# A change to a kernel

A Trainium2 kernel in Tile for eight cores. Each change is traced through the code before it is run; then its result is given, and at the end why.

## The inputs

From the reference program:

~~~python
D_MODEL = 2048
BATCH = 1
SEQ = 256
DEPTH = 1
CHUNK = 64
Q_BLOCK = 128
D_MIX = D_MODEL
A_HEADS = 8
A_DK = 64
A_DV = 2 * A_DK
A_WIDTH = A_HEADS * A_DV
B_HEADS = 4
B_WIDTH = D_MIX - A_WIDTH
B_DV = B_WIDTH // B_HEADS
B_DK = B_DV // 2
GATE_RANK = 16
GATE_TAU = 16.0
N_BUCKETS = 32
MAX_DISTANCE = 256
N_GROUPS = 4
EXPERTS_PER_GROUP = 8
N_EXPERTS = N_GROUPS * EXPERTS_PER_GROUP
TOP_K = 2
D_EXPERT = D_MODEL // 4
MOE_BLOCK = 128
EPS = 1e-6
NEG_INF = -1e30
SZ_QA = A_HEADS * 2 * A_DK
SZ_KA = A_HEADS * 2 * A_DK
SZ_VA = A_WIDTH
SZ_QB = B_HEADS * B_DK
SZ_KB = B_HEADS * B_DK
SZ_VB = B_WIDTH
SZ_RB = B_WIDTH
SZ_ZB = GATE_RANK
D_IN = SZ_QA + SZ_KA + SZ_VA + SZ_QB + SZ_KB + SZ_VB + SZ_RB + SZ_ZB
kernel_name = "hybrid_diffattn_gla_hmoe_block"
_drawn_inputs = setup_float32
def setup_float32(seed: int = 0) -> dict:
    key = jax.random.key(0)
    ks = jax.random.split(key, 26)
    f32 = jnp.float32
    nrm = lambda k, shape, s: jax.random.normal(k, shape, f32) * s
    gain = lambda k, shape: 1.0 + 0.05 * jax.random.normal(k, shape, f32)
    D, L = D_MODEL, DEPTH
    return {
        "x": nrm(ks[0], (BATCH, SEQ, D), 1.0),
        "c": nrm(ks[1], (BATCH, D), 1.0),
        "rel_bias": nrm(ks[2], (N_BUCKETS, A_HEADS), 0.5),
        "w_ada": nrm(ks[3], (L, D, 6 * D), 0.5 * D ** -0.5),
        "b_ada": nrm(ks[4], (L, 6 * D), 0.02),
        "g_pre_mix": gain(ks[5], (L, D)),
        "g_post_mix": gain(ks[6], (L, D)),
        "w_in": nrm(ks[7], (L, D, D_IN), D ** -0.5),
        "w_alpha": nrm(ks[8], (L, GATE_RANK, B_HEADS * B_DK), GATE_RANK ** -0.5),
        "b_alpha": nrm(ks[9], (L, B_HEADS * B_DK), 0.1),
        "lam_q1": nrm(ks[10], (L, A_DK), 0.1),
        "lam_k1": nrm(ks[11], (L, A_DK), 0.1),
        "lam_q2": nrm(ks[12], (L, A_DK), 0.1),
        "lam_k2": nrm(ks[13], (L, A_DK), 0.1),
        "g_sub_a": gain(ks[14], (L, A_DV)),
        "g_norm_b": gain(ks[15], (L, B_DV)),
        "w_out": nrm(ks[16], (L, D_MIX, D), D_MIX ** -0.5),
        "g_pre_ffn": gain(ks[17], (L, D)),
        "g_post_ffn": gain(ks[18], (L, D)),
        "w_router_g": nrm(ks[19], (L, D, N_GROUPS), D ** -0.5),
        "b_router_g": nrm(ks[20], (L, N_GROUPS), 0.01),
        "w_router_e": nrm(ks[21], (L, D, N_EXPERTS), D ** -0.5),
        "b_router_e": nrm(ks[22], (L, N_EXPERTS), 0.01),
        "w1": nrm(ks[23], (L, N_EXPERTS, D, D_EXPERT), D ** -0.5),
        "w3": nrm(ks[24], (L, N_EXPERTS, D, D_EXPERT), D ** -0.5),
        "w2": nrm(ks[25], (L, N_EXPERTS, D_EXPERT, D), D_EXPERT ** -0.5),
    }
def setup_float32(seed=0):
    import zlib
    import numpy as np
    out = dict(_drawn_inputs(seed))
    spreads = {}
    factors = {'lam_q1': 4.51, 'g_post_ffn': 3.868, 'b_router_g': 8.0, 'b_router_e': 3.975}
    for name, (base, spread) in spreads.items():
        noise = np.random.default_rng([zlib.crc32(name.encode()), seed]).standard_normal(out[name].shape)
        drawn = base * np.exp(spread * noise) if base else spread * noise
        out[name] = __import__('jax').numpy.asarray(drawn.astype(out[name].dtype))
    for name, factor in factors.items():
        out[name] = (out[name] * factor).astype(out[name].dtype)
    return out
def setup_inputs():
    return {k: jnp.asarray(v).astype(jnp.bfloat16) for k, v in setup_float32(0).items()}
~~~

## The kernel

This version passes the check below.

~~~python
import numpy as np
from concourse import mybir
import concourse.bass as bass
A = mybir.AluOpType
AF = mybir.ActivationFunctionType
AX = mybir.AxisListType
BF = mybir.dt.bfloat16
F16 = mybir.dt.float16
F32 = mybir.dt.float32
NP_BF = mybir.dt.np(mybir.dt.bfloat16) if hasattr(mybir.dt, "np") else None
G8 = [list(range(8))]
CAP = 64
NBIG = 8
EPS = 1e-6
def input_shard_spec():
    all8 = ("core_a", "core_b", "hbm")
    quad = ("core_b", "hbm")
    return {
        "w1": (None, all8, None, None),
        "w3": (None, all8, None, None),
        "w2": (None, all8, None, None),
        "w_out": (None, all8, None),
        "rel_bias": (None, quad),
        "w_alpha": (None, None, quad),
        "b_alpha": (None, quad),
    }
def _bucket(rel):
    nb, mx = 16, 8
    n = np.abs(rel)
    nf = np.maximum(n, 1).astype(np.float32)
    large = mx + (np.log(nf / np.float32(mx)) / np.float32(np.log(256 / mx)) * np.float32(nb - mx)).astype(np.int32)
    large = np.minimum(large, nb - 1)
    return np.where(rel > 0, nb, 0) + np.where(n < mx, n, large)
def _constants():
    p = np.arange(128)
    eye = np.eye(128, dtype=np.float32)
    upper = (p[:, None] < p[None, :]).astype(np.float32)
    ones = np.ones((128, 128), np.float32)
    same = (p[:, None] // 64) == (p[None, :] // 64)
    rev = ((p[:, None] > p[None, :]) & same).astype(np.float32) / 16.0
    ind = np.stack([(p // 64 == n).astype(np.float32) / 16.0 for n in range(2)], 1)
    c16 = np.concatenate([eye, upper, ones, rev, ind], 1).astype(np.float16)
    blk = (p[:, None] // 4 == p[None, :] // 4).astype(np.float32)
    iota = np.broadcast_to(np.arange(CAP, dtype=np.float32), (128, CAP))
    c32 = np.concatenate([eye, blk, iota], 1).astype(np.float32)
    u = np.arange(384) - 256
    oh = np.zeros((32, 384), np.float32)
    oh[_bucket(u), np.arange(384)] = 8.0
    flag = np.zeros((8, 128, 2), np.float32)
    flag[:4, :, 0] = 1.0
    flag[4:, :, 1] = 1.0
    return c16, c32, oh.astype(np.float16), flag
def kernel(tc, ins, outs):
    nc = tc.nc
    PE, V, S, Q, GP = nc.tensor, nc.vector, nc.scalar, nc.sync, nc.gpsimd
    c16n, c32n, ohn, flagn = _constants()
    c16d = nc.inline_tensor(c16n, name="c16d")
    c32d = nc.inline_tensor(c32n, name="c32d")
    ohd = nc.inline_tensor(ohn, name="ohd")
    flagd = nc.inline_tensor(flagn, name="flagd")
    biasd = nc.dram_tensor("bias_skew", [128 * 1024 + 1024], BF)
    S.preload_act_table_set("natural_log_exp_and_others")
    from contextlib import ExitStack
    with ExitStack() as es:
        pool = es.enter_context(tc.sbuf_pool(name="keep", bufs=1))
        big = es.enter_context(tc.sbuf_pool(name="big", bufs=NBIG))
        pp = es.enter_context(tc.psum_pool(name="pp", bufs=8))
        xhp = es.enter_context(tc.sbuf_pool(name="xhp", bufs=1))
        cur = [pool]
        early = ExitStack()
        late = ExitStack()
        epool = early.enter_context(tc.sbuf_pool(name="early", bufs=1))
        def K(name, shape, dt):
            return pool.tile(shape, dt, name=name)
        def T(name, shape, dt, tag=None, bufs=None):
            return cur[0].tile(shape, dt, name=name, tag=tag or name, bufs=bufs)
        cur[0] = epool
        def B(name, shape, dt=BF):
            return big.tile(shape, dt, name=name, tag="big")
        def P(name, shape, dt=F32):
            return pp.tile(shape, dt, name=name, tag="ps")
        xh = xhp.tile([128, 2, 4096], F16, name="xh", tag="xh")
        xs = xh[:, 1].bitcast(BF).rearrange("p (c f) -> p c f", c=2)
        Q.dma_start(out=xs, in_=ins["x"][0].rearrange("(c p) f -> p c f", p=128))
        c16 = K("c16", [128, 514], F16)
        S.dma_start(out=c16[:], in_=c16d[:])
        rows = T("rows", [95, 128], BF)
        rv = lambda nm: ins[nm][0].rearrange("(r f) -> r f", f=128)
        S.dma_start(out=rows[0:16, :], in_=rv("c"))
        S.dma_start(out=rows[16:32, :], in_=rv("g_pre_mix"))
        for i, nm in enumerate(("g_post_mix", "g_pre_ffn", "g_post_ffn")):
            S.dma_start(out=rows[32 + 16 * i : 48 + 16 * i, :], in_=rv(nm))
        S.dma_start(out=rows[80:81, :], in_=ins["g_sub_a"][:, :])
        S.dma_start(out=rows[81:83, :], in_=rv("g_norm_b"))
        relb = T("relb", [32, 2], BF)
        GP.dma_start(out=relb[:], in_=ins["rel_bias"][:, :])
        oh = T("oh", [32, 384], F16)
        GP.dma_start(out=oh[:], in_=ohd[:])
        pid = nc.sync.partition_id()
        isb = Q.snap(pid // 4)
        r4 = nc.s_assert_within(Q.snap(pid - isb * 4), 0, 3)
        stp = nc.s_assert_within(Q.snap((256 - isb * 128) * r4), 0, 768)
        off0 = nc.s_assert_within(Q.snap(stp + isb * 3072), 0, 3456)
        off1 = nc.s_assert_within(Q.snap(stp + 128 + isb * 3456), 128, 3968)
        off2 = nc.s_assert_within(Q.snap(1024 + r4 * 256 + isb * 3072), 1024, 4864)
        off3 = nc.s_assert_within(Q.snap(2048 + r4 * 256 + isb * 3072), 2048, 5888)
        hist = []
        def dep(i, on):
            tc.add_manual_dep(
                i.ins, on.ins.name,
                mybir.DependencyInfo(mybir.DependencyClass.Sync, mybir.DependencyReason.DATA),
                reason="throttle",
            )
        def wdma(out, in_):
            i = Q.dma_start(out=out, in_=in_)
            if len(hist) >= 2:
                dep(i, hist[-2])
            hist.append(i)
            return i
        wada = ins["w_ada"][0].rearrange("(k p) (j f) -> p k j f", p=128, j=6)
        wa1 = B("wa1", [128, 2, 16, 256])
        for j in range(2):
            wdma(wa1[:, j], wada[:, :, j, bass.ds(pid * 256, 256)])
        Q.dma_start(
            out=rows[83:95, :],
            in_=ins["b_ada"][0].rearrange("(j f) -> j f", j=6)[:, bass.ds(pid * 256, 256)].rearrange("j (b f) -> j b f", f=128),
        )
        flag = K("flag", [128, 2], F32)
        Q.dma_start(out=flag[:], in_=flagd[bass.ds(pid, 1)].rearrange("a p f -> (a p) f"))
        c32 = K("c32", [128, 256 + CAP], F32)
        S.dma_start(out=c32[:], in_=c32d[:])
        ident = c16[:, 0:128]
        upper = c16[:, 128:256]
        ones16 = c16[:, 256:384]
        revm = c16[:, 384:512]
        indm = c16[:, 512:514]
        ident32 = c32[:, 0:128]
        blk4 = c32[:, 128:256]
        iota = c32[:, 256 : 256 + CAP]
        w_in = ins["w_in"][0].rearrange("(k p) f -> p k f", p=128)
        wibt = B("wib", [128, 8192])
        wib = wibt[:, 0 : 16 * 272].rearrange("p (k f) -> p k f", k=16)
        wdma(wib[:, :, 256:272], w_in[:, :, 6144:6160])
        wdma(wib[:, :, 0:256], w_in[:, :, bass.ds(off3, 256)])
        idb = K("idb", [128, 128], BF)
        V.tensor_copy(idb[:], ident)
        psv = P("psv", [128, 95], BF)
        PE.transpose(psv[:, :], rows[:, :], idb[0:95, 0:95])
        vec = T("vec", [128, 95], F32)
        V.tensor_copy(vec[:], psv[:])
        cT, gpreT = vec[:, 0:16], vec[:, 16:32]
        gpmT, gpfT, gqfT = (vec[:, 32 + 16 * i : 48 + 16 * i] for i in range(3))
        bada1, bada2 = vec[:, 83:87], vec[:, 87:95]
        sg = T("sg", [128, 16], F32)
        V.tensor_scalar_max(sg[:], cT, -80.0)
        S.activation(sg[:], sg[:], AF.Exp, scale=-1.0)
        V.tensor_scalar_add(sg[:], sg[:], 1.0)
        V.reciprocal(sg[:], sg[:])
        sc = T("sc", [128, 16], F16)
        V.tensor_mul(sc[:], sg[:], cT)
        rexp = T("rexp", [32, 2, 128], F16)
        V.tensor_copy(rexp[:], relb[:].unsqueeze(2).to_broadcast([32, 2, 128]))
        bvs = T("bvs", [128, 2, 512], BF)
        GP.memset(bvs[:], 0.0)
        bt0 = T("bt0", [128, 2, 128], BF)
        bt1 = T("bt1", [128, 2, 256], BF)
        GP.memset(bt0[0:64, :, 64:128], -8e30)
        GP.memset(bt1[0:64, :, 192:256], -8e30)
        for h in range(2):
            pb = P("pb", [128, 512])
            PE.matmul(pb[:, 0:384], lhsT=rexp[:, h, :], rhs=oh[:], start=True, stop=True)
            V.tensor_copy(bvs[:, h, 0:384], pb[:, 0:384])
        GP.dma_start(out=biasd[0 : 128 * 1024].rearrange("(p f) -> p f", p=128), in_=bvs[:].rearrange("p a b -> p (a b)"))
        bsk = biasd[0 : 128 * 1023].rearrange("(p w) -> p w", w=1023)
        def bias_loads():
            for b, bt, nk in ((0, bt0, 128), (1, bt1, 256)):
                for q in range(2):
                    nq = nk - 64 * (1 - q)
                    o = 256 - 128 * b
                    src = biasd[o : o + 127 * 1023 + 512 + nk].unsqueeze(0)
                    src = bass.AP(biasd[:].tensor, o + q * 64 * 1023, [[1023, 64], [512, 2], [1, nq]])
                    GP.dma_start(out=bt[64 * q : 64 * q + 64, :, 0:nq], in_=src)
        st = T("st", [128, 2], F32)
        xn = xh[:, 0].rearrange("p (c f) -> p c f", c=2)
        for c in range(2):
            S.activation(xn[:, c, :], xs[:, c, :], AF.Square, accum_out=st[:, c : c + 1])
        def rstd(out, ss, n, name):
            V.tensor_scalar(out=out, in0=ss, scalar1=1.0 / n, scalar2=EPS, op0=A.mult, op1=A.add)
            S.activation(out, out, AF.Ln)
            S.activation(out, out, AF.Exp, scale=-0.5)
        rx = T("rx", [128, 2], F32)
        rstd(rx[:], st[:], 2048, "rx")
        for c in range(2):
            V.tensor_scalar(out=xn[:, c, :], in0=xs[:, c, :], scalar1=rx[:, c : c + 1], scalar2=None, op0=A.mult)
        pa = P("pa", [128, 4])
        for j in range(2):
            for b in range(2):
                for k in range(16):
                    PE.matmul(
                        pa[:, 2 * j + b : 2 * j + b + 1], lhsT=wa1[:, j, k, b * 128 : (b + 1) * 128],
                        rhs=sc[:, k : k + 1], start=k == 0, stop=k == 15,
                    )
        a1 = T("a1", [128, 4], F32)
        a1i = V.tensor_add(a1[:], pa[:], bada1)
        a1g = T("a1g", [128, 8, 4], F32)
        def exchange(stream, pairs, **kw):
            with tc.collective(
                replica_groups=G8, shared_outs=[sy for _, _, sy in pairs], sems=len(pairs), stream=stream
            ) as cc:
                incs = []
                for (o, i, sy), sem in zip(pairs, cc.sems):
                    incs.append(cc.remote_dma_broadcast_einops(o, i, remote_sem=sem, **kw))
                for (o, i, sy), sem, inc in zip(pairs, cc.sems, incs):
                    cc.wait_inc(sem, inc, acquire=[sy])
        exchange("s0", [(a1g[:], a1[:], a1g[:])], repeat="R p f -> S p R f")
        bias_loads()
        wia = B("wia", [128, 16, 512])
        i = wdma(wia[:, :, 256:512], w_in[:, :, bass.ds(off2, 256)])
        dep(i, a1i)
        wdma(wia[:, :, 0:128], w_in[:, :, bass.ds(off0, 128)])
        wdma(wia[:, :, 128:256], w_in[:, :, bass.ds(off1, 128)])
        wa2 = [B(f"wa2{i}", [128, 2, 16, 256]) for i in range(2)]
        for j in range(4):
            wdma(wa2[j // 2][:, j % 2], wada[:, :, 2 + j, bass.ds(pid * 256, 256)])
        wout = xh[:, 0].bitcast(BF).rearrange("p (c f) -> p c f", c=2)
        lamr = T("lamr", [128, 4, 64], BF)
        for i, nm in enumerate(("lam_q1", "lam_k1", "lam_q2", "lam_k2")):
            GP.dma_start(out=lamr[:, i, :], in_=ins[nm][0:1, :].broadcast_to([128, 64]))
        wal = T("wal", [17, 128], BF)
        GP.dma_start(out=wal[0:16, :], in_=ins["w_alpha"][0])
        GP.dma_start(out=wal[16:17, :], in_=ins["b_alpha"][:, :])
        w13 = []
        w2c = []
        def load_w13(e):
            r = []
            for nm in ("w1", "w3"):
                t = B(f"{nm}_{e}", [128, 16, 512])
                src = ins[nm][0, e].rearrange("(k p) f -> p k f", p=128)
                for h in range(2):
                    wdma(t[:, 8 * h : 8 * h + 8, :], src[:, 8 * h : 8 * h + 8, :])
                r.append(t)
            w13.append(r)
        def load_w2(n):
            t = B(f"w2_{n}", [128, 4, 4, 512])
            for e in range(4):
                src = ins["w2"][0, e].rearrange("(f p) d -> p f d", p=128)
                wdma(t[:, e], src[:, :, n * 512 : (n + 1) * 512])
            w2c.append(t)
        amul = T("amul", [128, 8, 2], F32)
        V.scalar_tensor_tensor(
            out=amul[:], in0=a1g[:, :, 2:4], scalar=1.0, in1=gpreT.rearrange("p (r b) -> p r b", b=2), op0=A.add, op1=A.mult
        )
        hT = xh[:, 1].rearrange("p (k t) -> p k t", k=16)
        for k4 in range(4):
            pt = P("pt", [128, 4, 256], F16)
            for i in range(4):
                k = 4 * k4 + i
                for c in range(2):
                    PE.transpose(pt[:, i, c * 128 : (c + 1) * 128], xn[:, c, k * 128 : (k + 1) * 128], ident)
            for i in range(4):
                k = 4 * k4 + i
                am, sh = amul[:, k // 2, k % 2 : k % 2 + 1], a1g[:, k // 2, k % 2 : k % 2 + 1]
                if k % 2 == 0:
                    V.tensor_scalar(out=hT[:, k, :], in0=pt[:, i, :], scalar1=am, scalar2=sh, op0=A.mult, op1=A.add)
                else:
                    S.activation(hT[:, k, :], pt[:, i, :], AF.Identity, scale=am, bias=sh)
        wdma(wout, ins["w_out"][0].rearrange("(c p) f -> p c f", p=128))
        xo = K("xo", [128, 4, 128], BF)
        xsrc = ins["x"][0].rearrange("(c s j) (n t f) -> c t s j n f", c=2, s=8, n=4, t=4)
        for c in range(2):
            for t in range(4):
                Q.dma_start(
                    out=xo[4 * c + t :: 8, :, :],
                    in_=xsrc[c, t, bass.ds(pid, 1)].rearrange("a j n f -> (a j) n f"),
                )
        for e in range(4):
            load_w13(e)
        for n in range(4):
            load_w2(n)
        qkT = T("qkT", [128, 4, 256], F16)
        kvb = T("kvb", [128, 2, 384], F16)
        vA = T("vA", [128, 2, 256], F16)
        z16 = T("z16", [128, 2, 16], F16)
        zT = T("zT", [32, 256], F16)
        GP.memset(zT[:], 1.0)
        sr = T("sr", [128, 2, 256], F32)
        for c in range(2):
            ps = P("psb", [128, 272])
            for k in range(16):
                PE.matmul(ps[:], lhsT=hT[:, k, c * 128 : (c + 1) * 128], rhs=wib[:, k, :], start=k == 0, stop=k == 15)
            V.tensor_copy(z16[:, c, :], ps[:, 256:272])
            V.tensor_copy(vA[:, c, :], ps[:, 0:256])
        pzt = P("pzt", [16, 2, 128], F16)
        def proj(b):
            ps = P("ps", [128, 256])
            for k in range(16):
                PE.matmul(ps[:], lhsT=wia[:, k, b * 128 : (b + 1) * 128], rhs=hT[:, k, :], start=k == 0, stop=k == 15)
            (V.tensor_copy if b % 2 else S.copy)(qkT[:, b, :], ps[:])
        proj(2)
        for c in range(2):
            PE.transpose(pzt[:, c, :], z16[:, c, :], ident)
        V.tensor_copy(zT[0:16, :], pzt[:].rearrange("p c f -> p (c f)"))
        pal = P("pal", [128, 2, 128])
        for c in range(2):
            PE.matmul(pal[:, c, :], lhsT=zT[0:17, c * 128 : (c + 1) * 128], rhs=wal[:], start=True, stop=True)
        proj(3)
        na = T("na", [128, 2, 128], F32)
        S.activation(na[:], pal[:], AF.Abs)
        S.activation(na[:], na[:], AF.Exp, scale=-1.0)
        S.activation(na[:], na[:], AF.Ln, bias=1.0)
        la = T("la", [128, 2, 128], F16)
        V.scalar_tensor_tensor(out=la[:], in0=pal[:], scalar=0.0, in1=na[:], op0=A.min, op1=A.subtract)
        prv = P("prv", [128, 2, 128])
        PE.matmul(prv[:], lhsT=revm, rhs=la[:], start=True, stop=True)
        ptt = P("ptt", [128, 4])
        for c in range(2):
            PE.matmul(ptt[:, 2 * c : 2 * c + 2], lhsT=la[:, c, :], rhs=indm, start=True, stop=True)
        proj(0)
        er = T("er", [128, 2, 128], F32)
        S.activation(er[:], prv[:], AF.Exp)
        dec = T("dec", [128, 4], F32)
        S.activation(dec[:], ptt[:], AF.Exp)
        proj(1)
        pkv_ = P("pkvT", [128, 2, 3, 128], F16)
        for b in (2, 3, 1):
            for c in range(2):
                PE.transpose(pkv_[:, c, b - 1, :], qkT[:, b, c * 128 : (c + 1) * 128], ident)
        kd = T("kd", [128, 2, 128], F16)
        V.tensor_copy(kvb[:, 0].rearrange("p (b f) -> p b f", b=3), pkv_[:, 0])
        S.copy(kvb[:, 1].rearrange("p (b f) -> p b f", b=3), pkv_[:, 1])
        V.tensor_mul(kd[:], kvb[:, :, 0:128], er[:])
        lt = T("lt", [128, 2, 64], F32)
        GP.tensor_tensor(out=lt[:], in0=lamr[:, 0::2, :], in1=lamr[:, 1::2, :], op=A.mult)
        ld = T("ld", [128, 2], F32)
        V.tensor_reduce(ld[:], lt[:], AX.X, A.add)
        S.activation(ld[:], ld[:], AF.Exp)
        nlam = T("nlam", [128, 1], F32)
        GP.tensor_scalar(out=nlam[:], in0=ld[:, 1:2], scalar1=ld[:, 0:1], scalar2=-0.2, op0=A.subtract, op1=A.add)
        gsel = T("gsel", [128, 2], F32)
        ga = T("ga", [128, 1], F32)
        GP.tensor_scalar(out=ga[:], in0=vec[:, 80:81], scalar1=flag[:, 0:1], scalar2=0.8, op0=A.mult, op1=A.mult)
        GP.tensor_scalar(out=gsel[:], in0=vec[:, 81:83], scalar1=flag[:, 1:2], scalar2=ga[:, 0:1], op0=A.mult, op1=A.add)
        mx = T("mx", [128, 2, 2, 2], F32)
        sm = T("sm", [128, 2, 2, 2], F32)
        pe_ = {}
        def scores(b, m):
            bt, nk = ((bt0, 128), (bt1, 256))[b]
            ps = P("pss", [128, 2, nk])
            for j in range(2):
                PE.matmul(ps[:, j, :], lhsT=ident, rhs=bt[:, j, :], start=True, stop=False)
                PE.matmul(
                    ps[:, j, :], lhsT=qkT[64 * m : 64 * m + 64, j, b * 128 : (b + 1) * 128],
                    rhs=qkT[64 * m : 64 * m + 64, 2 + j, 0:nk], start=False, stop=True,
                )
            V.tensor_reduce(mx[:, m, b, :], ps[:], AX.X, A.max)
            V.tensor_scalar(out=mx[:, m, b, :], in0=mx[:, m, b, :], scalar1=-0.125, scalar2=None, op0=A.mult)
            pr = T(f"pr{m}{b}", [128, 2, nk], F16)
            for j in range(2):
                S.activation(
                    pr[:, j, :], ps[:, j, :], AF.Exp, scale=0.125, bias=mx[:, m, b, j : j + 1],
                    accum_out=sm[:, m, b, j : j + 1],
                )
            pe_[m, b] = pr
        kv = []
        for h in range(2):
            ps = P("pkv", [128, 2, 256])
            for c in range(2):
                PE.matmul(
                    ps[:, c, :], lhsT=kd[64 * h : 64 * h + 64, c, :], rhs=kvb[64 * h : 64 * h + 64, c, 128:384],
                    start=True, stop=True,
                )
            kv.append(ps)
        stt = T("stt", [128, 4, 256], F32)
        s16 = T("s16", [128, 4, 256], F16)
        oB = []
        def state(n):
            c, h = n // 2, n % 2
            if n == 0:
                V.tensor_copy(stt[:, 0, :], kv[0][:, 0, :])
            else:
                V.scalar_tensor_tensor(
                    out=stt[:, n, :], in0=stt[:, n - 1, :], scalar=dec[:, n : n + 1], in1=kv[h][:, c, :], op0=A.mult, op1=A.add
                )
            GP.tensor_scalar(out=s16[:, n, :], in0=stt[:, n, :], scalar1=128.0 ** -0.5, scalar2=None, op0=A.mult)
        for n, (b, m) in enumerate(((1, 0), (1, 1), (0, 0), (0, 1))):
            scores(b, m)
            state(n)
        srf = sr[:].rearrange("p c f -> p (c f)")
        vf = vA[:].rearrange("p c f -> p (c f)")
        S.activation(srf, vf, AF.Exp, scale=-1.0)
        V.tensor_scalar_min(srf, srf, 2.0 ** 60)
        S.activation(srf, srf, AF.Ln, bias=1.0)
        S.activation(srf, srf, AF.Exp, scale=-1.0)
        GP.tensor_tensor(out=srf, in0=srf, in1=vf, op=A.mult)
        rc = T("rc", [128, 2, 2, 2], F32)
        V.reciprocal(rc[:].rearrange("p a b c -> p (a b c)"), sm[:].rearrange("p a b c -> p (a b c)"))
        V.tensor_scalar(
            out=rc[:, 1].rearrange("p b c -> p (b c)"), in0=rc[:, 1].rearrange("p b c -> p (b c)"),
            scalar1=nlam[:, 0:1], scalar2=None, op0=A.mult,
        )
        pdt = P("pdt", [128, 2, 3, 128], F16)
        for b, nk in ((1, 256), (0, 128)):
            for j in range(2):
                t = T(f"t{b}{j}", [128, nk], F16)
                V.tensor_scalar(out=t[:], in0=pe_[1, b][:, j, :], scalar1=rc[:, 1, b, j : j + 1], scalar2=None, op0=A.mult)
                pd = T(f"pd{b}{j}", [128, nk], F16)
                V.scalar_tensor_tensor(
                    out=pd[:], in0=pe_[0, b][:, j, :], scalar=rc[:, 0, b, j : j + 1], in1=t[:], op0=A.mult, op1=A.add
                )
                for k in range(b + 1):
                    PE.transpose(pdt[:, j, b + k, :], pd[:, k * 128 : (k + 1) * 128], ident)
        for c in range(2):
            po = P("poB", [128, 256])
            for h in range(2):
                n = 2 * c + h
                PE.matmul(
                    po[64 * h : 64 * h + 64, :], lhsT=qkT[:, 0, n * 64 : n * 64 + 64], rhs=s16[:, n, :], start=True, stop=True
                )
            oB.append(po)
        pdT = T("pdT", [128, 2, 3, 128], F16)
        for j in range(2):
            (V.tensor_copy if j else S.copy)(pdT[:, j], pdt[:, j])
        ssq = T("ssq", [128, 2, 3], F32)
        junk = T("junk", [128, 256], F16)
        for c in range(2):
            S.activation(junk[:], oB[c][:], AF.Square, accum_out=ssq[:, c, 2:3])
        oA = []
        for b in range(2):
            ps = P("poA", [128, 256])
            for j in range(2):
                for k in range(b + 1):
                    PE.matmul(
                        ps[:, j * 128 : (j + 1) * 128], lhsT=pdT[:, j, b + k, :],
                        rhs=vA[:, k, j * 128 : (j + 1) * 128], start=k == 0, stop=k == b,
                    )
            oA.append(ps)
        for c in range(2):
            for j in range(2):
                S.activation(junk[:, 0:128], oA[c][:, j * 128 : (j + 1) * 128], AF.Square, accum_out=ssq[:, c, j : j + 1])
        pa2 = P("pa2", [128, 8])
        for j in range(4):
            for b in range(2):
                for k in range(16):
                    PE.matmul(
                        pa2[:, 2 * j + b : 2 * j + b + 1], lhsT=wa2[j // 2][:, j % 2, k, b * 128 : (b + 1) * 128],
                        rhs=sc[:, k : k + 1], start=k == 0, stop=k == 15,
                    )
        rs = T("rs", [128, 2, 3], F32)
        V.tensor_scalar(out=rs[:, :, 0:2], in0=ssq[:, :, 0:2], scalar1=1.0 / 128, scalar2=EPS, op0=A.mult, op1=A.add)
        V.tensor_scalar(out=rs[:, :, 2:3], in0=ssq[:, :, 2:3], scalar1=1.0 / 256, scalar2=EPS, op0=A.mult, op1=A.add)
        rsf = rs[:].rearrange("p a b -> p (a b)")
        S.activation(rsf, rsf, AF.Ln)
        S.activation(rsf, rsf, AF.Exp, scale=-0.5)
        V.tensor_scalar(out=rs[:, :, 0:2], in0=rs[:, :, 0:2], scalar1=flag[:, 0:1], scalar2=None, op0=A.mult)
        V.tensor_scalar(out=rs[:, :, 2:3], in0=rs[:, :, 2:3], scalar1=flag[:, 1:2], scalar2=None, op0=A.mult)
        pmx = P("pmx", [128, 2, 2, 128], F16)
        for c in range(2):
            tb = T(f"tb{c}", [128, 256], F32)
            V.scalar_tensor_tensor(out=tb[:], in0=oB[c][:], scalar=rs[:, c, 2:3], in1=sr[:, c, :], op0=A.mult, op1=A.mult)
            om = T(f"om{c}", [128, 256], F16)
            for j in range(2):
                V.scalar_tensor_tensor(
                    out=om[:, j * 128 : (j + 1) * 128], in0=oA[c][:, j * 128 : (j + 1) * 128], scalar=rs[:, c, j : j + 1],
                    in1=tb[:, j * 128 : (j + 1) * 128], op0=A.mult, op1=A.add,
                )
                PE.transpose(pmx[:, j, c, :], om[:, j * 128 : (j + 1) * 128], ident)
        mixT = K("mixT", [128, 2, 256], F16)
        for j in range(2):
            V.tensor_scalar(
                out=mixT[:, j, :], in0=pmx[:, j].rearrange("p c f -> p (c f)"), scalar1=gsel[:, j : j + 1], scalar2=None, op0=A.mult
            )
        a2 = T("a2", [128, 8], F32)
        V.tensor_add(a2[:], pa2[:], bada2)
        a2g = T("a2g", [128, 8, 8], F32)
        exchange("s1", [(a2g[:], a2[:], a2g[:])], repeat="R p f -> S p R f")
        wr = K("wr", [128, 16, 36], F32)
        wrb = T("wrb", [128, 16, 36], BF)
        GP.dma_start(out=wrb[:, :, 0:4], in_=ins["w_router_g"][0].rearrange("(k p) e -> p k e", p=128))
        GP.dma_start(out=wrb[:, :, 4:36], in_=ins["w_router_e"][0].rearrange("(k p) e -> p k e", p=128))
        brr = K("brr", [32, 36], BF)
        GP.dma_start(out=brr[:, 0:4], in_=ins["b_router_g"][0:1, :].broadcast_to([32, 4]))
        GP.dma_start(out=brr[:, 4:36], in_=ins["b_router_e"][0:1, :].broadcast_to([32, 32]))
        GP.tensor_copy(wr[:], wrb[:])
        def modulation():
            av = a2g[:].rearrange("p r (j b) -> p j r b", j=4)
            gt = T("gt", [128, 4, 16], F32)
            g16 = lambda t: t.rearrange("p (r b) -> p r b", b=2)
            gtr = gt[:].rearrange("p v (r b) -> p v r b", b=2)
            V.tensor_mul(gtr[:, 0], av[:, 0], g16(gpmT))
            V.tensor_copy(gtr[:, 1], av[:, 1])
            V.scalar_tensor_tensor(out=gtr[:, 2], in0=av[:, 2], scalar=1.0, in1=g16(gpfT), op0=A.add, op1=A.mult)
            V.tensor_mul(gtr[:, 3], av[:, 3], g16(gqfT))
            hi = T("hi", [128, 4, 16], F16)
            lo = T("lo", [128, 4, 16], F16)
            V.tensor_copy(hi[:], gt[:])
            V.tensor_tensor(out=lo[:], in0=gt[:], in1=hi[:], op=A.subtract)
            wide = []
            for part, eng in ((hi, GP), (lo, V)):
                t = T("wide", [128, 16, 32, 4], F16, tag=f"wide{len(wide)}")
                eng.tensor_copy(t[:], part[:].rearrange("p v (n t) -> p (v n) t", t=4).unsqueeze(2).to_broadcast([128, 16, 32, 4]))
                wide.append(t)
            res = []
            for v, nm in enumerate(("g1", "shf", "g2", "g3")):
                ps = P("pgx", [128, 4, 128])
                for n in range(4):
                    for i, part in enumerate(wide):
                        lt_ = part[:, 4 * v + n].rearrange("p a b -> p (a b)")
                        PE.matmul(ps[:, n, :], lhsT=lt_, rhs=ident, start=i == 0, stop=i == 1)
                t = K(nm, [128, 4, 128], F32)
                (V.tensor_copy if v % 2 else S.copy)(t[:], ps[:])
                res.append(t)
            return res
        g1, shf, g2, g3 = modulation()
        early.close()
        cur[0] = late.enter_context(tc.sbuf_pool(name="late", bufs=1, reuse_waits="tile"))
        yo, rsv = [], []
        for n in range(4):
            yt = T(f"yo{n}", [128, 2, 512], F16)
            for c in range(2):
                ps = P("pyo", [128, 512])
                for b in range(2):
                    PE.matmul(
                        ps[:], lhsT=mixT[:, b, c * 128 : (c + 1) * 128], rhs=wout[:, b, n * 512 : (n + 1) * 512],
                        start=b == 0, stop=b == 1,
                    )
                (V.tensor_copy if c else S.copy)(yt[:, c, :], ps[:])
            yo.append(yt)
            rsv.append(T(f"rsv{n}", [128, 8, 128], F16))
        def scatter_reduce(stream, srcs, dsts):
            pairs = []
            for s_, d_ in zip(srcs, dsts):
                o = d_[:].rearrange_multi_partition("(j c t) r f -> j c t r f", j=16, c=2, t=4)
                pairs.append((o, s_[:].rearrange("p c (t f) -> p c t f", t=4), o.to_physical()))
            exchange(stream, pairs, rearrange="R (S j) c t f -> S j c t R f")
        scatter_reduce("s0", yo, rsv)
        y1 = P("y1", [128, 4, 128])
        for n in range(4):
            for r in range(8):
                PE.matmul(y1[:, n, :], lhsT=ident, rhs=rsv[n][:, r, :], start=r == 0, stop=r == 7)
        sq5 = T("sq5", [128, 512], F16)
        def group_rstd(out, src, name):
            ss = T(name + "s", [128, 1], F32)
            S.activation(sq5[:], src, AF.Square, accum_out=ss[:])
            ps = P("pgr", [128, 1])
            PE.matmul(ps[:], lhsT=blk4, rhs=ss[:], start=True, stop=True)
            rstd(out, ps[:], 2048, name)
        fl = lambda t: t.rearrange("p n f -> p (n f)")
        r1 = T("r1", [128, 1], F32)
        group_rstd(r1[:], fl(y1[:]), "r1")
        x2 = T("x2", [128, 4, 128], F32)
        V.scalar_tensor_tensor(out=fl(x2[:]), in0=fl(y1[:]), scalar=r1[:, 0:1], in1=fl(g1[:]), op0=A.mult, op1=A.mult)
        V.tensor_add(fl(x2[:]), fl(x2[:]), fl(xo[:]))
        r2 = T("r2", [128, 1], F32)
        group_rstd(r2[:], fl(x2[:]), "r2")
        h2 = T("h2", [128, 4, 128], F32)
        V.scalar_tensor_tensor(out=fl(h2[:]), in0=fl(x2[:]), scalar=r2[:, 0:1], in1=fl(g2[:]), op0=A.mult, op1=A.mult)
        V.tensor_add(h2[:], h2[:], shf[:])
        h16, hg = [], []
        for n in range(4):
            t = T(f"h16{n}", [128, 128], F16)
            GP.tensor_copy(t[:], h2[:, n, :])
            h16.append(t)
            hg.append(T(f"hg{n}", [128, 2, 512], F16, tag=f"hg{n}"))
        def gather(stream, srcs, dsts):
            pairs = []
            for s_, d_ in zip(srcs, dsts):
                i = s_[:].rearrange_multi_partition("(j c t) f -> j c t f", j=16, c=2, t=4)
                o = d_[:].rearrange("p c (t f) -> p c t f", t=4)
                pairs.append((o, i, d_[:].rearrange("p c f -> p (c f)")))
            exchange(stream, pairs, repeat="R j c t f -> S (R j) c t f")
        ph = P("ph", [128, 4, 128])
        for n in range(4):
            PE.transpose(ph[:, n, :], h2[:, n, :], ident32)
        h2T = T("h2T", [128, 4, 128], F32)
        V.tensor_copy(h2T[:, 0:2, :], ph[:, 0:2, :])
        S.copy(h2T[:, 2:4, :], ph[:, 2:4, :])
        pl = P("pl", [32, 36])
        for n in range(4):
            for t in range(4):
                PE.matmul(
                    pl[:], lhsT=h2T[:, n, t::4], rhs=wr[:, 4 * n + t, :], start=n + t == 0, stop=n + t == 6
                )
        lg = T("lg", [32, 36], F32)
        V.tensor_add(lg[:], pl[:], brr[:])
        gm = T("gm", [32, 8], F32)
        V.tensor_reduce(gm[:, 0:1], lg[:, 0:4], AX.X, A.max)
        V.tensor_scalar(out=gm[:, 1:2], in0=gm[:, 0:1], scalar1=-1.0, scalar2=None, op0=A.mult)
        ge = T("ge", [32, 4], F32)
        S.activation(ge[:], lg[:, 0:4], AF.Exp, bias=gm[:, 1:2], accum_out=gm[:, 2:3])
        gs = T("gs", [32, 4], F32)
        V.tensor_scalar(out=gs[:], in0=lg[:, 0:4], scalar1=gm[:, 0:1], scalar2=None, op0=A.is_ge)
        V.tensor_scalar(out=gs[:], in0=gs[:], scalar1=1e30, scalar2=-1e30, op0=A.mult, op1=A.add)
        em = T("em", [32, 4, 8], F32)
        V.tensor_tensor(
            out=em[:], in0=lg[:, 4:36].rearrange("p (g e) -> p g e", g=4), in1=gs[:].unsqueeze(2).to_broadcast([32, 4, 8]), op=A.add
        )
        emf = em[:].rearrange("p g e -> p (g e)")
        t8 = T("t8", [32, 8], F32)
        V.max(t8[:], emf)
        V.tensor_scalar(out=gm[:, 3:4], in0=t8[:, 0:1], scalar1=-1.0, scalar2=None, op0=A.mult)
        ex = T("ex", [32, 32], F32)
        S.activation(ex[:], emf, AF.Exp, bias=gm[:, 3:4])
        S.activation(gm[:, 4:5], t8[:, 1:2], AF.Exp, bias=gm[:, 3:4])
        V.tensor_scalar(out=gm[:, 5:6], in0=gm[:, 4:5], scalar1=1.0, scalar2=gm[:, 2:3], op0=A.add, op1=A.mult)
        V.reciprocal(gm[:, 6:7], gm[:, 5:6])
        cw = T("cw", [32, 32], F32)
        V.scalar_tensor_tensor(out=cw[:], in0=emf, scalar=t8[:, 1:2], in1=ex[:], op0=A.is_ge, op1=A.mult)
        V.tensor_scalar(out=cw[:], in0=cw[:], scalar1=gm[:, 6:7], scalar2=None, op0=A.mult)
        gather("s0", h16, hg)
        cwl = T("cwl", [128, 2, 4], F32)
        ci = cw[:].rearrange_multi_partition("(j c) e -> j c e", j=16, c=2)
        exchange("s1", [(cwl[:], ci, cwl[:])], rearrange="R j c (S e) -> S (R j) c e")
        mk = T("mk", [128, 2, 4], F16)
        V.tensor_scalar(out=mk[:], in0=cwl[:], scalar1=0.0, scalar2=None, op0=A.is_gt)
        mk32 = T("mk32", [128, 2, 4], F32)
        V.tensor_scalar(out=mk32[:], in0=cwl[:], scalar1=0.0, scalar2=None, op0=A.is_gt)
        ppos = P("ppos", [128, 2, 4])
        PE.matmul(ppos[:, 0, :], lhsT=upper, rhs=mk[:, 0, :], start=True, stop=True)
        PE.matmul(ppos[:, 1, :], lhsT=ones16, rhs=mk[:, 0, :], start=True, stop=False)
        PE.matmul(ppos[:, 1, :], lhsT=upper, rhs=mk[:, 1, :], start=False, stop=True)
        pos = T("pos", [128, 2, 4], F32)
        V.tensor_copy(pos[:], ppos[:])
        sg_ = T("sgt", [128, 2, 4, CAP], F16)
        sw = T("sw", [128, 2, 4, CAP], F16)
        for c in range(2):
            for e in range(4):
                V.tensor_scalar(
                    out=sg_[:, c, e, :], in0=iota, scalar1=pos[:, c, e : e + 1], scalar2=mk32[:, c, e : e + 1],
                    op0=A.is_equal, op1=A.mult,
                )
        for c in range(2):
            for e in range(4):
                GP.tensor_scalar(
                    out=sw[:, c, e, :], in0=sg_[:, c, e, :], scalar1=cwl[:, c, e : e + 1], scalar2=None, op0=A.mult,
                )
        pst = P("pst", [128, 2, 2, 128], F16)
        for c in range(2):
            for pr in range(2):
                PE.transpose(pst[:, pr, c, :], sw[:, c, 2 * pr : 2 * pr + 2, :].rearrange("p a b -> p (a b)"), ident)
        swT = T("swT", [128, 2, 2, 128], F16)
        V.tensor_copy(swT[:], pst[:])
        hTg = hT
        for k2 in range(8):
            ps = P("phg", [128, 2, 256])
            for i in range(2):
                k = 2 * k2 + i
                n, t = k // 4, k % 4
                for c in range(2):
                    PE.matmul(
                        ps[:, i, :], lhsT=hg[n][:, c, t * 128 : (t + 1) * 128],
                        rhs=sg_[:, c].rearrange("p a b -> p (a b)"), start=c == 0, stop=c == 1,
                    )
            (V.tensor_copy if k2 % 2 else S.copy)(hTg[:, 2 * k2 : 2 * k2 + 2, :], ps[:])
        hid = []
        for e in range(4):
            pab = []
            for i in range(2):
                ps = P("pab", [128, 4, CAP])
                for f in range(4):
                    for k in range(16):
                        PE.matmul(
                            ps[:, f, :], lhsT=w13[e][i][:, k, f * 128 : (f + 1) * 128],
                            rhs=hTg[:, k, e * CAP : (e + 1) * CAP], start=k == 0, stop=k == 15,
                        )
                pab.append(ps)
            sl = T(f"sl{e}", [128, 4, CAP], F32, tag="sl", bufs=2)
            S.activation(sl[:], pab[0][:], AF.Silu)
            hd = T(f"hid{e}", [128, 4, CAP], F16)
            V.tensor_mul(hd[:], sl[:], pab[1][:])
            hid.append(hd)
        y2o, rs2 = [], []
        for n in range(4):
            ycs = []
            for pr in range(2):
                ps = P("pyc", [128, 512])
                for f in range(4):
                    for i in range(2):
                        PE.matmul(
                            ps[64 * i : 64 * i + 64, :], lhsT=hid[2 * pr + i][:, f, :], rhs=w2c[n][:, 2 * pr + i, f, :],
                            start=f == 0, stop=f == 3,
                        )
                t = T(f"yc{n}{pr}", [128, 512], F16, tag=f"yc{pr}", bufs=2)
                (V.tensor_copy if pr else S.copy)(t[:], ps[:])
                ycs.append(t)
            yt = yo[n]
            for c in range(2):
                ps = P("pys", [128, 512])
                for pr in range(2):
                    PE.matmul(ps[:], lhsT=swT[:, pr, c, :], rhs=ycs[pr][:], start=pr == 0, stop=pr == 1)
                (V.tensor_copy if c else S.copy)(yt[:, c, :], ps[:])
            y2o.append(yt)
            rs2.append(rsv[n])
        scatter_reduce("s2", y2o, rs2)
        y2 = P("y2", [128, 4, 128])
        for n in range(4):
            for r in range(8):
                PE.matmul(y2[:, n, :], lhsT=ident, rhs=rs2[n][:, r, :], start=r == 0, stop=r == 7)
        r3 = T("r3", [128, 1], F32)
        group_rstd(r3[:], fl(y2[:]), "r3")
        fo, of = [], []
        for n in range(4):
            t = T(f"ft{n}", [128, 128], F32, tag="ft", bufs=2)
            V.scalar_tensor_tensor(out=t[:], in0=y2[:, n, :], scalar=r3[:, 0:1], in1=g3[:, n, :], op0=A.mult, op1=A.mult)
            o = T(f"fo{n}", [128, 128], BF)
            V.tensor_add(o[:], t[:], x2[:, n, :])
            fo.append(o)
            of.append(T(f"of{n}", [128, 2, 512], BF, tag=f"hg{n}"))
        gather("s3", fo, of)
        od = outs[0][0].rearrange("(c p) f -> p c f", p=128)
        for n in range(4):
            Q.dma_start(out=od[:, :, n * 512 : (n + 1) * 512], in_=of[n][:])
        late.close()
~~~

## The check

Each version is built for the chip and then run in the instruction-level simulator with its race detector on. The run must end, and the outputs must be finite and agree with the reference within bounds. A version can fail by a data race, a semaphore race, a deadlock, NaN or inf, wrong values, a read of memory that it has not written, or a refusal by the build. The simulator fills memory that was never written with NaN and refuses most reads of bytes that still belong to an earlier tile. Tile gives a tile its slot at its first write; tiles of one tag take their slots in the order in which the code first writes them, while other ready work may be reordered; a deadlock over slots is found when the kernel is built.

## Change 1, to the kernel above

~~~diff
--- before.py
+++ after.py
@@ -111,22 +111,23 @@
                 mybir.DependencyInfo(mybir.DependencyClass.Sync, mybir.DependencyReason.DATA),
                 reason="throttle",
             )
-        def wdma(out, in_):
+        def wdma(out, in_, small=False):
             i = Q.dma_start(out=out, in_=in_)
-            if len(hist) >= 2:
-                dep(i, hist[-2])
+            back = 3 if small else 2
+            if len(hist) >= back:
+                dep(i, hist[-back])
             hist.append(i)
             return i
-        wada = ins["w_ada"][0].rearrange("(k p) (j f) -> p k j f", p=128, j=6)
-        wa1 = B("wa1", [128, 2, 16, 256])
-        for j in range(2):
-            wdma(wa1[:, j], wada[:, :, j, bass.ds(pid * 256, 256)])
         Q.dma_start(
             out=rows[83:95, :],
             in_=ins["b_ada"][0].rearrange("(j f) -> j f", j=6)[:, bass.ds(pid * 256, 256)].rearrange("j (b f) -> j b f", f=128),
         )
         flag = K("flag", [128, 2], F32)
         Q.dma_start(out=flag[:], in_=flagd[bass.ds(pid, 1)].rearrange("a p f -> (a p) f"))
+        wada = ins["w_ada"][0].rearrange("(k p) (j f) -> p k j f", p=128, j=6)
+        wa1 = B("wa1", [128, 2, 16, 256])
+        for j in range(2):
+            wdma(wa1[:, j], wada[:, :, j, bass.ds(pid * 256, 256)])
         c32 = K("c32", [128, 256 + CAP], F32)
         S.dma_start(out=c32[:], in_=c32d[:])
         ident = c16[:, 0:128]
@@ -146,7 +147,7 @@
         V.tensor_copy(idb[:], ident)
         psv = P("psv", [128, 95], BF)
         PE.transpose(psv[:, :], rows[:, :], idb[0:95, 0:95])
-        vec = T("vec", [128, 95], F32)
+        vec = K("vec", [128, 95], F32)
         V.tensor_copy(vec[:], psv[:])
         cT, gpreT = vec[:, 0:16], vec[:, 16:32]
         gpmT, gpfT, gqfT = (vec[:, 32 + 16 * i : 48 + 16 * i] for i in range(3))
@@ -244,7 +245,7 @@
             t = B(f"w2_{n}", [128, 4, 4, 512])
             for e in range(4):
                 src = ins["w2"][0, e].rearrange("(f p) d -> p f d", p=128)
-                wdma(t[:, e], src[:, :, n * 512 : (n + 1) * 512])
+                wdma(t[:, e], src[:, :, n * 512 : (n + 1) * 512], n > 0 or e > 1)
             w2c.append(t)
         amul = T("amul", [128, 8, 2], F32)
         V.scalar_tensor_tensor(
@@ -260,7 +261,7 @@
             for i in range(4):
                 k = 4 * k4 + i
                 am, sh = amul[:, k // 2, k % 2 : k % 2 + 1], a1g[:, k // 2, k % 2 : k % 2 + 1]
-                if k % 2 == 0:
+                if k % 8 not in (1, 4, 6):
                     V.tensor_scalar(out=hT[:, k, :], in0=pt[:, i, :], scalar1=am, scalar2=sh, op0=A.mult, op1=A.add)
                 else:
                     S.activation(hT[:, k, :], pt[:, i, :], AF.Identity, scale=am, bias=sh)
@@ -361,6 +362,14 @@
                     accum_out=sm[:, m, b, j : j + 1],
                 )
             pe_[m, b] = pr
+        pa2 = P("pa2", [128, 8])
+        def ada2(j):
+            for b in range(2):
+                for k in range(16):
+                    PE.matmul(
+                        pa2[:, 2 * j + b : 2 * j + b + 1], lhsT=wa2[j // 2][:, j % 2, k, b * 128 : (b + 1) * 128],
+                        rhs=sc[:, k : k + 1], start=k == 0, stop=k == 15,
+                    )
         kv = []
         for h in range(2):
             ps = P("pkv", [128, 2, 256])
@@ -385,6 +394,8 @@
         for n, (b, m) in enumerate(((1, 0), (1, 1), (0, 0), (0, 1))):
             scores(b, m)
             state(n)
+            if n % 2:
+                ada2(n // 2)
         srf = sr[:].rearrange("p c f -> p (c f)")
         vf = vA[:].rearrange("p c f -> p (c f)")
         S.activation(srf, vf, AF.Exp, scale=-1.0)
@@ -417,6 +428,7 @@
                     po[64 * h : 64 * h + 64, :], lhsT=qkT[:, 0, n * 64 : n * 64 + 64], rhs=s16[:, n, :], start=True, stop=True
                 )
             oB.append(po)
+        ada2(2)
         pdT = T("pdT", [128, 2, 3, 128], F16)
         for j in range(2):
             (V.tensor_copy if j else S.copy)(pdT[:, j], pdt[:, j])
@@ -434,17 +446,14 @@
                         rhs=vA[:, k, j * 128 : (j + 1) * 128], start=k == 0, stop=k == b,
                     )
             oA.append(ps)
+        ada2(3)
         for c in range(2):
             for j in range(2):
                 S.activation(junk[:, 0:128], oA[c][:, j * 128 : (j + 1) * 128], AF.Square, accum_out=ssq[:, c, j : j + 1])
-        pa2 = P("pa2", [128, 8])
-        for j in range(4):
-            for b in range(2):
-                for k in range(16):
-                    PE.matmul(
-                        pa2[:, 2 * j + b : 2 * j + b + 1], lhsT=wa2[j // 2][:, j % 2, k, b * 128 : (b + 1) * 128],
-                        rhs=sc[:, k : k + 1], start=k == 0, stop=k == 15,
-                    )
+        a2 = T("a2", [128, 8], F32)
+        V.tensor_add(a2[:], pa2[:], bada2)
+        a2g = K("a2g", [128, 8, 8], F32)
+        exchange("s1", [(a2g[:], a2[:], a2g[:])], repeat="R p f -> S p R f")
         rs = T("rs", [128, 2, 3], F32)
         V.tensor_scalar(out=rs[:, :, 0:2], in0=ssq[:, :, 0:2], scalar1=1.0 / 128, scalar2=EPS, op0=A.mult, op1=A.add)
         V.tensor_scalar(out=rs[:, :, 2:3], in0=ssq[:, :, 2:3], scalar1=1.0 / 256, scalar2=EPS, op0=A.mult, op1=A.add)
@@ -469,10 +478,6 @@
             V.tensor_scalar(
                 out=mixT[:, j, :], in0=pmx[:, j].rearrange("p c f -> p (c f)"), scalar1=gsel[:, j : j + 1], scalar2=None, op0=A.mult
             )
-        a2 = T("a2", [128, 8], F32)
-        V.tensor_add(a2[:], pa2[:], bada2)
-        a2g = T("a2g", [128, 8, 8], F32)
-        exchange("s1", [(a2g[:], a2[:], a2g[:])], repeat="R p f -> S p R f")
         wr = K("wr", [128, 16, 36], F32)
         wrb = T("wrb", [128, 16, 36], BF)
         GP.dma_start(out=wrb[:, :, 0:4], in_=ins["w_router_g"][0].rearrange("(k p) e -> p k e", p=128))
@@ -495,7 +500,7 @@
             V.tensor_copy(hi[:], gt[:])
             V.tensor_tensor(out=lo[:], in0=gt[:], in1=hi[:], op=A.subtract)
             wide = []
-            for part, eng in ((hi, GP), (lo, V)):
+            for part, eng in ((hi, V), (lo, V)):
                 t = T("wide", [128, 16, 32, 4], F16, tag=f"wide{len(wide)}")
                 eng.tensor_copy(t[:], part[:].rearrange("p v (n t) -> p (v n) t", t=4).unsqueeze(2).to_broadcast([128, 16, 32, 4]))
                 wide.append(t)
@@ -510,7 +515,6 @@
                 (V.tensor_copy if v % 2 else S.copy)(t[:], ps[:])
                 res.append(t)
             return res
-        g1, shf, g2, g3 = modulation()
         early.close()
         cur[0] = late.enter_context(tc.sbuf_pool(name="late", bufs=1, reuse_waits="tile"))
         yo, rsv = [], []
@@ -533,6 +537,7 @@
                 pairs.append((o, s_[:].rearrange("p c (t f) -> p c t f", t=4), o.to_physical()))
             exchange(stream, pairs, rearrange="R (S j) c t f -> S j c t R f")
         scatter_reduce("s0", yo, rsv)
+        g1, shf, g2, g3 = modulation()
         y1 = P("y1", [128, 4, 128])
         for n in range(4):
             for r in range(8):
@@ -668,41 +673,42 @@
             hd = T(f"hid{e}", [128, 4, CAP], F16)
             V.tensor_mul(hd[:], sl[:], pab[1][:])
             hid.append(hd)
-        y2o, rs2 = [], []
-        for n in range(4):
-            ycs = []
+        S.preload_act_table_set("natural_log_exp_and_others")
+        for n in range(4):
+            pys = [P("pys", [128, 512]) for c in range(2)]
             for pr in range(2):
                 ps = P("pyc", [128, 512])
-                for f in range(4):
-                    for i in range(2):
-                        PE.matmul(
-                            ps[64 * i : 64 * i + 64, :], lhsT=hid[2 * pr + i][:, f, :], rhs=w2c[n][:, 2 * pr + i, f, :],
-                            start=f == 0, stop=f == 3,
-                        )
+                order = [(f, i) for f in range(4) for i in range(2)] if n < 3 else [(f, i) for i in range(2) for f in range(4)]
+                for f, i in order:
+                    PE.matmul(
+                        ps[64 * i : 64 * i + 64, :], lhsT=hid[2 * pr + i][:, f, :], rhs=w2c[n][:, 2 * pr + i, f, :],
+                        start=f == 0, stop=f == 3,
+                    )
                 t = T(f"yc{n}{pr}", [128, 512], F16, tag=f"yc{pr}", bufs=2)
-                (V.tensor_copy if pr else S.copy)(t[:], ps[:])
-                ycs.append(t)
+                S.copy(t[:, 0:256], ps[:, 0:256])
+                V.tensor_copy(t[:, 256:512], ps[:, 256:512])
+                for c in range(2):
+                    PE.matmul(pys[c][:], lhsT=swT[:, pr, c, :], rhs=t[:], start=pr == 0, stop=pr == 1)
             yt = yo[n]
-            for c in range(2):
-                ps = P("pys", [128, 512])
-                for pr in range(2):
-                    PE.matmul(ps[:], lhsT=swT[:, pr, c, :], rhs=ycs[pr][:], start=pr == 0, stop=pr == 1)
-                (V.tensor_copy if c else S.copy)(yt[:, c, :], ps[:])
-            y2o.append(yt)
-            rs2.append(rsv[n])
-        scatter_reduce("s2", y2o, rs2)
+            S.copy(yt[:, 0, :], pys[0][:])
+            V.tensor_copy(yt[:, 1, :], pys[1][:])
+        scatter_reduce("s2", yo, rsv)
         y2 = P("y2", [128, 4, 128])
+        yg = T("yg", [128, 4, 128], F32)
+        ss3 = T("ss3", [128, 4], F32)
+        pg3 = P("pgr", [128, 1])
         for n in range(4):
             for r in range(8):
-                PE.matmul(y2[:, n, :], lhsT=ident, rhs=rs2[n][:, r, :], start=r == 0, stop=r == 7)
+                PE.matmul(y2[:, n, :], lhsT=ident, rhs=rsv[n][:, r, :], start=r == 0, stop=r == 7)
+            S.activation(sq5[:, 0:128], y2[:, n, :], AF.Square, accum_out=ss3[:, n : n + 1])
+            V.tensor_mul(yg[:, n, :], y2[:, n, :], g3[:, n, :])
+            PE.matmul(pg3[:], lhsT=blk4, rhs=ss3[:, n : n + 1], start=n == 0, stop=n == 3)
         r3 = T("r3", [128, 1], F32)
-        group_rstd(r3[:], fl(y2[:]), "r3")
+        rstd(r3[:], pg3[:], 2048, "r3")
         fo, of = [], []
         for n in range(4):
-            t = T(f"ft{n}", [128, 128], F32, tag="ft", bufs=2)
-            V.scalar_tensor_tensor(out=t[:], in0=y2[:, n, :], scalar=r3[:, 0:1], in1=g3[:, n, :], op0=A.mult, op1=A.mult)
             o = T(f"fo{n}", [128, 128], BF)
-            V.tensor_add(o[:], t[:], x2[:, n, :])
+            V.scalar_tensor_tensor(out=o[:], in0=yg[:, n, :], scalar=r3[:, 0:1], in1=x2[:, n, :], op0=A.mult, op1=A.add)
             fo.append(o)
             of.append(T(f"of{n}", [128, 2, 512], BF, tag=f"hg{n}"))
         gather("s3", fo, of)
~~~

### Trace

1. Diff in order.
- `wdma` gets `small`: a dependency on `hist[-3]` instead of `hist[-2]`, used by `load_w2` for `n > 0 or e > 1`.
- The `b_ada` and `flag` loads move above the two `wa1` loads.
- `vec` (380 B) moves to the keep pool.
- The ACT/DVE split of the 16 `hT` slices changes.
- `pa2` is declared before `kv`; `ada2(0..3)` spreads its matmuls over the attention part.
- `a2`, `a2g` and exchange `s1` move ahead of `rs`; `a2g` (256 B) goes to keep.
- `hi` is widened on V.
- `modulation()` moves behind `early.close()` and the first `scatter_reduce`, so its `T` tiles use the late pool.
- The w2 loop opens two `pys` banks and splits the evacuation; `preload_act_table_set` is added.
- The tail adds `yg`, `ss3`, `pg3`, and drops `ft`.

2. Throttle. Does `hist[-back]` run off the list? The guard `len(hist) >= back` covers it, and many loads precede w2. Tile still makes the data waits on each slot. The `rows[83:95]` load still precedes its reader, `PE.transpose(psv...)`. Closed.

3. `hT` split: for k%8 in {1,4,6} ACT writes, for {0,2,3,5,7} DVE writes. All 16 slices are written once. Both engines read the `pt` bank, and Tile serializes same-bank pairs.

4. `pa2` sits in one bank. Can a `start=True` in a later column harm an earlier one? The Trainium skill's PSUM page says `first_mm` clears bits over the bank and leaves data alone. Each column runs k=0..15 to its end before the next starts: column 0 in `ada2(0)`, column 7 in `ada2(3)`. Nothing accumulates onto a finished column. `sc` and `wa2` are alive throughout.

5. Do eight PSUM slots suffice? First writes run kv0, kv1, pss(1,0), pss(1,1), `pa2`, pss(0,0), pss(0,1), `pdt`: eight. Then poB0, poB1 can follow kv0, kv1, whose last readers are `state(2)` and `state(3)`; poA0, poA1 follow the first two score tiles, read by their activations; `pmx` can follow `pa2`, released by `V.tensor_add(a2[:], pa2[:], bada2)`, which stands before `pmx` and needs only `ada2(3)`. No cycle.

6. Big slots: first eight are wa1, wib, wia, wa20, wa21, w1_0, w3_0, w1_1. Then w3_1, w1_2, w3_2 reuse the first three, w1_3 and w3_3 reuse wa20 and wa21. The latter two wait for `ada2(1)` and `ada2(3)`, which need no later weight. Closed.

7. Does the moved `modulation()` read closed tiles? It reads `a2g` and `gpmT`, `gpfT`, `gqfT`, views of `vec`. Both are now `K`, so they outlive `early.close()`. Writers: the `s1` exchange and `V.tensor_copy(vec[:], psv[:])`. `gt`, `hi`, `lo` and both wides are written before they are read; each of the four `gtr` rows is filled.

8. Where do those tiles go? `T` resolves `cur[0]`, now the late pool with bufs=1. `wide0` and `wide1` are [16,32,4] F16 = 4096 B each. They no longer share space with late tiles. Bytes per partition, padded to 32:
- big: 8 x 16384 = 131072. xh: 2 x 4096 x 2 = 16384. Together 147456.
- keep: c16 1056, flag 32, c32 1280, idb 256, vec 384, xo 1024, mixT 1024, a2g 256, wr 2304, brr 96, g1/shf/g2/g3 8192. Sum 15904.
- Running total 163360.

9. Late pool: yo 8192, rsv 8192 (16384); wides 8192 (24576); gt, hi, lo 512 (25088); sq5 1024 (26112); x2, h2 4096 (30208); h16 1024 (31232); hg 8192, shared by `of` (39424); h2T 2048 (41472). Router and position tiles: lg 160, gm/ge/gs/t8 128, em/ex/cw 384, cwl/mk/mk32/pos 128 = 800 (42272). sgt, sw, swT 3072 (45344); sl 2 x 1024 (47392); hid 4 x 512 (49440); yc 2 tags x 2 x 1024 = 4096 (53536); fo 1024 (54560); yg 2048 (56608); r1s, r1, r2s, r2, r3, ss3 192 (56800).

10. Total 163360 + 56800 = 220160 B. The Trainium skill's SBUF page gives 224 KiB per partition less 16 KiB of descriptor scratch, 208 KiB = 212992 B. The excess is 7168 B. Is the sum itself off? For the old version: keep less vec and a2g is 15264; late without the wides, gt/hi/lo, yg and ss3 but with ft 1024 and r3s 32 is 47072. 147456 + 15264 + 47072 = 209792, under the limit by 3200 B. So the passing code agrees with the limit, and growth of 10368 B exceeds that room.

11. Could tags of one pool overlap once a tile is dead? Without `offset=`, each tag owns its slots in a pool; only equal tags share. `wide0`, `wide1` and `yg` have tags of their own, and no line closes the late pool before the end.

12. The w2 loop: `pys` for c=0,1 are open across both pr in separate banks, `pyc` in a third. The two half evacuations share a bank and are serialized. At n=3 the order runs i=0 then i=1 in different quadrants, so the `start` of i=1 leaves i=0's bits. All four (f,i) groups per half are complete.

13. Tail: `pg3` is a bank of its own, with start at n=0 and stop at n=3, so y2's starts do not clear it. `tensor_mul(yg, y2, g3)` has one PSUM input. (y2·g3)·r3 + x2 equals the old formula. `ss3` columns are each written before use.

14. Weighing: ordering, banks, names and arithmetic close. The space sum does not; it does not depend on the schedule and would be met at the build. The forecast is a refusal for lack of SBUF space, with residual doubt only about how exactly the allocator counts.

Verdict before the run: the build refuses it (chance of passing: 17 in 100).

### Result

The version was refused by the build.

~~~text
ValueError: Not enough space for pool "late" with 55.46875 kb per partition, max_allocated=0 in MemoryType.SB. There was 48.3125 kb per partition left
Pool allocated at kernel.py:590
~~~

## Trying a fix

Steps 8 to 10 found it: "late" needs 55.46875 KiB, their 56800 B; 48.3125 KiB, 49472 B, is left. At least 7328 B must go. Both wides take 8192 B, exactly `xh[:, 1]`, idle between the `hT` reads and the `hTg` writes.

~~~diff
--- before.py
+++ after.py
@@ -502,6 +502,7 @@
             wide = []
             for part, eng in ((hi, V), (lo, V)):
-                t = T("wide", [128, 16, 32, 4], F16, tag=f"wide{len(wide)}")
-                eng.tensor_copy(t[:], part[:].rearrange("p v (n t) -> p (v n) t", t=4).unsqueeze(2).to_broadcast([128, 16, 32, 4]))
+                w0 = 2048 * len(wide)
+                t = xh[:, 1, w0 : w0 + 2048].rearrange("p (a b t) -> p a b t", b=32, t=4)
+                eng.tensor_copy(t, part[:].rearrange("p v (n t) -> p (v n) t", t=4).unsqueeze(2).to_broadcast([128, 16, 32, 4]))
                 wide.append(t)
             res = []
~~~

The late pool falls to 48608 B, 864 B under the space left. The two copies wait for the projections' reads of `hT`, and the `hTg` writes wait for the `pgx` matmuls, all earlier in the code, so no cycle arises. `wout` lies in the other half of `xh` and stays intact. The remaining risk is a fault elsewhere in the change that the refusal hid, above all in slot order or the collectives. Chance of passing: 85 in 100.

The patched version passed the check.

The run confirms the patch: the build accepts the pools, and the simulator passes the version, which was not run on a chip. The patch cures the fault for the check. The change stays whole, with `modulation()` still behind the first `scatter_reduce`. What is given up is independence of space: the `hTg` writes now also wait for the matmuls that read the wide tiles. The run does not measure the 864 B of slack.

## Why change 1 failed

Without `offset=`, a pool reserves the sum of its tags' slots, and tiles with different tags do not share one even when one is dead. The rule comes from the message and the code: `T` takes whatever pool stands in `cur[0]`. In the first kernel the `T` tiles of `modulation()` stood in "early", whose space is given back before "late" opens; the change moves the call behind that switch, so they add 8704 B to "late".

On a chip. The build refuses this version, so no program exists and nothing reaches a chip.

The trace in hindsight. The forecast was right, and steps 8 to 10 decided it: step 9's way of counting the late pool holds to the byte.

Step 10 is false in "The excess is 7168 B": the message gives 56800 - 49472 = 7328 B. "Under the limit by 3200 B" becomes 3040 B if the same 160 B were reserved there (not run). Step 8's listed tiles recount to 163360 B, but 163520 B were occupied under a 212992 B limit. The printed lines do not place the other 160 B.

The refused version never reached the simulator, so its other checks, from throttle to tail, were not run there. The patched version keeps those lines and passed, which agrees with their conclusions without testing each one alone.

To carry over. When a helper that allocates through a current-pool variable is moved past a pool switch, add its tiles by tag to the new pool, with everything still open beside it, and compare the sum with the space that a partition has.
